# Start-up loads, first accumulation step and RMS-norm statistic matmuls of the fused block

A Trainium2 kernel in Tile, reviewed for correctness before it was run.

## The reference

~~~python
import math
import jax, jax.numpy as jnp
from jax import lax
import numpy as np
D_MODEL = 1024
BATCH = 1
SEQ = 512
DEPTH = 1
HEAD_DIM = 64
N_HEADS_DSA = 8
N_HEADS_MOBA = 8
N_IDX_HEADS = 4
IDX_DIM = 64
DSA_TOPK = 256
MOBA_BLOCK = 256
MOBA_TOPK = 3
N_BUCKETS = 32
MAX_DISTANCE = 128
D_FF = 2816
Q_BLOCK = 128
MOBA_Q_CHUNK = 32
EPS = 1e-6
W_DSA = N_HEADS_DSA * HEAD_DIM
W_MOBA = N_HEADS_MOBA * HEAD_DIM
W_IDX_Q = N_IDX_HEADS * IDX_DIM
SPLIT_SIZES = (W_DSA, W_DSA, W_DSA, W_MOBA, W_MOBA, W_MOBA, W_IDX_Q, IDX_DIM, N_IDX_HEADS, 2 * D_MODEL)
SPLIT_POINTS = tuple(int(v) for v in np.cumsum(SPLIT_SIZES)[:-1])
D_IN = int(sum(SPLIT_SIZES))
kernel_name = 'hybrid_dsa_moba_gated_macaron'
def rmsnorm(x, g):
    xf = x.astype(jnp.float32)
    y = xf * lax.rsqrt(jnp.mean(xf * xf, axis=-1, keepdims=True) + EPS)
    return (y * g.astype(jnp.float32)).astype(x.dtype)
def swiglu(x, w_gu, w_down):
    gate, up = jnp.split(x @ w_gu, 2, axis=-1)
    return (jax.nn.silu(gate) * up) @ w_down
def t5_bucket(dist):
    max_exact = N_BUCKETS // 2
    d = jnp.maximum(dist, 0)
    df = jnp.maximum(d, 1).astype(jnp.float32)
    large = max_exact + (jnp.log(df / max_exact) / math.log(MAX_DISTANCE / max_exact)
                         * (N_BUCKETS - max_exact)).astype(jnp.int32)
    large = jnp.minimum(large, N_BUCKETS - 1)
    return jnp.where(d < max_exact, d, large)
def dsa_attention(q, k, v, q_idx, k_idx, w_idx, bias_tab):
    B, S, H, Dh = q.shape
    topk = min(DSA_TOPK, S // 4)
    scale = Dh ** -0.5
    key_pos = jnp.arange(S)
    b_ix = jnp.arange(B)[:, None, None]
    k_idx_f = k_idx.astype(jnp.float32)
    def block(i):
        t0 = i * Q_BLOCK
        qb = lax.dynamic_slice_in_dim(q, t0, Q_BLOCK, axis=1)
        qib = lax.dynamic_slice_in_dim(q_idx, t0, Q_BLOCK, axis=1).astype(jnp.float32)
        wib = lax.dynamic_slice_in_dim(w_idx, t0, Q_BLOCK, axis=1).astype(jnp.float32)
        q_pos = t0 + jnp.arange(Q_BLOCK)
        dots = jnp.einsum('bqhd,bsd->bqhs', qib, k_idx_f) * (IDX_DIM ** -0.5)
        scores = jnp.einsum('bqh,bqhs->bqs', wib, jax.nn.relu(dots))
        causal = key_pos[None, :] <= q_pos[:, None]
        scores = jnp.where(causal[None], scores, -jnp.inf)
        _, idx = lax.top_k(scores, topk)
        k_sel = k[b_ix, idx]
        v_sel = v[b_ix, idx]
        logits = jnp.einsum('bqhd,bqkhd->bqhk', qb, k_sel).astype(jnp.float32) * scale
        dist = q_pos[None, :, None] - idx
        bias = bias_tab[t5_bucket(dist)].astype(jnp.float32)
        logits = logits + jnp.transpose(bias, (0, 1, 3, 2))
        logits = jnp.where((dist >= 0)[:, :, None, :], logits, -jnp.inf)
        p = jax.nn.softmax(logits, axis=-1)
        return jnp.einsum('bqhk,bqkhd->bqhd', p.astype(v.dtype), v_sel)
    outs = lax.map(block, jnp.arange(S // Q_BLOCK))
    return jnp.transpose(outs, (1, 0, 2, 3, 4)).reshape(B, S, H * Dh)
def moba_attention(q, k, v, bias_tab):
    B, S, H, Dh = q.shape
    scale = Dh ** -0.5
    nb = -(-S // MOBA_BLOCK)
    pad = nb * MOBA_BLOCK - S
    kp = jnp.pad(k, ((0, 0), (0, pad), (0, 0), (0, 0))).reshape(B, nb, MOBA_BLOCK, H, Dh)
    vp = jnp.pad(v, ((0, 0), (0, pad), (0, 0), (0, 0))).reshape(B, nb, MOBA_BLOCK, H, Dh)
    counts = jnp.minimum(S - jnp.arange(nb) * MOBA_BLOCK, MOBA_BLOCK).astype(jnp.float32)
    k_mean = kp.astype(jnp.float32).sum(axis=2) / counts[None, :, None, None]
    kbT = jnp.transpose(kp, (0, 3, 1, 2, 4))
    vbT = jnp.transpose(vp, (0, 3, 1, 2, 4))
    n_sel = min(MOBA_TOPK, nb - 1)
    C = MOBA_Q_CHUNK
    b_ix = jnp.arange(B)[:, None, None, None]
    h_ix = jnp.arange(H)[None, None, :, None]
    h_ix5 = jnp.arange(H)[None, None, :, None, None]
    blk_ids = jnp.arange(nb)
    offs = jnp.arange(MOBA_BLOCK)
    def chunk(i):
        t0 = i * C
        qc = lax.dynamic_slice_in_dim(q, t0, C, axis=1)
        q_pos = t0 + jnp.arange(C)
        own = q_pos // MOBA_BLOCK
        own_b = jnp.broadcast_to(own[None, :, None, None], (B, C, H, 1))
        if n_sel > 0:
            gate = jnp.einsum('bqhd,bnhd->bqhn', qc.astype(jnp.float32), k_mean)
            past = blk_ids[None, :] < own[:, None]
            gate = jnp.where(past[None, :, None, :], gate, -jnp.inf)
            _, sel = lax.top_k(gate, n_sel)
            blocks = jnp.concatenate([sel, own_b], axis=-1)
            blk_valid = jnp.concatenate([sel < own[None, :, None, None],
                                         jnp.ones((B, C, H, 1), bool)], axis=-1)
        else:
            blocks = own_b
            blk_valid = jnp.ones((B, C, H, 1), bool)
        k_g = kbT[b_ix, h_ix, blocks]
        v_g = vbT[b_ix, h_ix, blocks]
        logits = jnp.einsum('bqhd,bqhjld->bqhjl', qc, k_g).astype(jnp.float32) * scale
        key_pos = blocks[..., None] * MOBA_BLOCK + offs
        dist = q_pos[None, :, None, None, None] - key_pos
        logits = logits + bias_tab[t5_bucket(dist), h_ix5].astype(jnp.float32)
        valid = (dist >= 0) & blk_valid[..., None]
        logits = jnp.where(valid, logits, -jnp.inf)
        J = blocks.shape[-1]
        p = jax.nn.softmax(logits.reshape(B, C, H, J * MOBA_BLOCK), axis=-1)
        p = p.reshape(B, C, H, J, MOBA_BLOCK).astype(v.dtype)
        return jnp.einsum('bqhjl,bqhjld->bqhd', p, v_g)
    outs = lax.map(chunk, jnp.arange(S // C))
    return jnp.transpose(outs, (1, 0, 2, 3, 4)).reshape(B, S, H * Dh)
def setup_inputs(seed: int = 0) -> dict:
    key = jax.random.key(seed)
    ks = jax.random.split(key, 20)
    f32 = jnp.float32
    L = DEPTH
    def dense(k, shape):
        return jax.random.normal(k, shape, f32) * (shape[-2] ** -0.5)
    def gain(k, shape):
        return 1.0 + 0.02 * jax.random.normal(k, shape, f32)
    return {
        'x': jax.random.normal(ks[0], (BATCH, SEQ, D_MODEL), f32),
        'ffn1_norm': gain(ks[1], (L, D_MODEL)),
        'ffn1_w_gu': dense(ks[2], (L, D_MODEL, 2 * D_FF)),
        'ffn1_w_down': dense(ks[3], (L, D_FF, D_MODEL)),
        'mix_norm': gain(ks[4], (L, D_MODEL)),
        'w_in': dense(ks[5], (L, D_MODEL, D_IN)),
        'b_gate': 0.1 * jax.random.normal(ks[6], (L, 2 * D_MODEL), f32),
        'q_norm_dsa': gain(ks[7], (L, HEAD_DIM)),
        'k_norm_dsa': gain(ks[8], (L, HEAD_DIM)),
        'q_norm_moba': gain(ks[9], (L, HEAD_DIM)),
        'k_norm_moba': gain(ks[10], (L, HEAD_DIM)),
        'w_branch_dsa': dense(ks[11], (L, W_DSA, D_MODEL)),
        'w_branch_moba': dense(ks[12], (L, W_MOBA, D_MODEL)),
        'w_out': dense(ks[13], (L, D_MODEL, D_MODEL)),
        'ffn2_norm': gain(ks[14], (L, D_MODEL)),
        'ffn2_w_gu': dense(ks[15], (L, D_MODEL, 2 * D_FF)),
        'ffn2_w_down': dense(ks[16], (L, D_FF, D_MODEL)),
        'rel_bias': 0.1 * jax.random.normal(ks[17], (N_BUCKETS, N_HEADS_DSA + N_HEADS_MOBA), f32),
    }
def reference(x, ffn1_norm, ffn1_w_gu, ffn1_w_down, mix_norm, w_in, b_gate,
              q_norm_dsa, k_norm_dsa, q_norm_moba, k_norm_moba,
              w_branch_dsa, w_branch_moba, w_out,
              ffn2_norm, ffn2_w_gu, ffn2_w_down, rel_bias):
    B, S, _ = x.shape
    bias_dsa = rel_bias[:, :N_HEADS_DSA]
    bias_moba = rel_bias[:, N_HEADS_DSA:]
    h = x
    for l in range(DEPTH):
        h = h + 0.5 * swiglu(rmsnorm(h, ffn1_norm[l]), ffn1_w_gu[l], ffn1_w_down[l])
        u = rmsnorm(h, mix_norm[l])
        qa, ka, va, qb, kb, vb, qi, ki, wi, g = jnp.split(u @ w_in[l], SPLIT_POINTS, axis=-1)
        qa = rmsnorm(qa.reshape(B, S, N_HEADS_DSA, HEAD_DIM), q_norm_dsa[l])
        ka = rmsnorm(ka.reshape(B, S, N_HEADS_DSA, HEAD_DIM), k_norm_dsa[l])
        va = va.reshape(B, S, N_HEADS_DSA, HEAD_DIM)
        qb = rmsnorm(qb.reshape(B, S, N_HEADS_MOBA, HEAD_DIM), q_norm_moba[l])
        kb = rmsnorm(kb.reshape(B, S, N_HEADS_MOBA, HEAD_DIM), k_norm_moba[l])
        vb = vb.reshape(B, S, N_HEADS_MOBA, HEAD_DIM)
        qi = qi.reshape(B, S, N_IDX_HEADS, IDX_DIM)
        wi = wi * (N_IDX_HEADS ** -0.5)
        out_a = dsa_attention(qa, ka, va, qi, ki, wi, bias_dsa)
        out_b = moba_attention(qb, kb, vb, bias_moba)
        gates = jax.nn.sigmoid((g + b_gate[l]).astype(jnp.float32)).astype(h.dtype)
        g_a, g_b = jnp.split(gates, 2, axis=-1)
        mixed = g_a * (out_a @ w_branch_dsa[l]) + g_b * (out_b @ w_branch_moba[l])
        h = h + mixed @ w_out[l]
        h = h + 0.5 * swiglu(rmsnorm(h, ffn2_norm[l]), ffn2_w_gu[l], ffn2_w_down[l])
    return h
_drawn_inputs = setup_inputs
def setup_inputs(seed=0):
    import zlib
    import numpy as np
    out = dict(_drawn_inputs(seed))
    spreads = {}
    factors = {'ffn1_norm': 4.873,
     'mix_norm': 5.413,
     'b_gate': 8.0,
     'q_norm_dsa': 8.0,
     'k_norm_dsa': 8.0,
     'q_norm_moba': 8.0,
     'k_norm_moba': 8.0,
     'ffn2_norm': 7.302,
     'rel_bias': 5.91}
    for name, (base, spread) in spreads.items():
        noise = np.random.default_rng([zlib.crc32(name.encode()), seed]).standard_normal(out[name].shape)
        drawn = base * np.exp(spread * noise) if base else spread * noise
        out[name] = __import__('jax').numpy.asarray(drawn.astype(out[name].dtype))
    for name, factor in factors.items():
        out[name] = (out[name] * factor).astype(out[name].dtype)
    return out
~~~

## The kernel before

This version passed the check below.

~~~python
import math
from contextlib import ExitStack
import numpy as np
import concourse.bass as bass
import concourse.tile as tile
from concourse import mybir
from concourse._compat import with_exitstack
from concourse.masks import make_identity
F32 = mybir.dt.float32
F32R = mybir.dt.float32r
AF = mybir.ActivationFunctionType
ALU = mybir.AluOpType
P = 128
S = 512
D = 1024
F = 2816
DH = 64
NB = 32
TOPK = 128
EPS = 1e-6
BIG = 1e30
NQ = S // P
KD = D // P
NF = F // P
TMPS, RAWS = 7, 3
AHEAD_A, AHEAD_B, GATES, GATES_B = 16, 12, 7, 3
PIN, EVERY = (0, 20, 28, 31), 2
LAG, LAG_Q = 11, 4
SPIN, HURRY = 10, 200
C_QA, C_KA, C_VA, C_QB, C_KB, C_VB, C_QI, C_KI, C_G = 0, 512, 1024, 1536, 2048, 2560, 3072, 3328, 3396
U_QA, U_KA, U_QB, U_KB, U_QI, U_KI, U_G = 0, 4, 8, 12, 16, 18, 19
NOSYNC = mybir.DependencyInfo(mybir.DependencyClass.NoSync, mybir.DependencyReason.DATA)
def f32(ap):
    return ap.bitcast(F32)
@with_exitstack
def block_kernel(ctx, tc, x, gains, wgu1, wd1, w_in, w_v, wb_a, wb_b, w_out, wgu2, wd2, rel_bias, onehot, out):
    nc = tc.nc
    def pool(name, bufs=1, **kw):
        return ctx.enter_context(tc.tile_pool(name=name, bufs=bufs, **kw))
    cp = pool("const")
    sb = pool("sb")
    ps = pool("ps", space=bass.MemoryType.PSUM)
    dr = pool("dr", space=bass.MemoryType.DRAM)
    uid = [0]
    group = {"kind": None, "ops": [], "load": None}
    def table_op(kind, *a, **k):
        def after(prior, make):
            op = make()
            for x in prior:
                tc.add_manual_dep(op.ins, x.ins.name, NOSYNC, reason="table set")
            return op
        if group["kind"] != kind:
            prior, group["kind"], group["ops"], group["load"] = group["ops"][-16:], kind, [], None
            group["load"] = after(prior, lambda: nc.scalar.preload_act_table_set(kind))
        op = after([group["load"]], lambda: nc.scalar.activation(*a, **k))
        group["ops"].append(op)
        return op
    def sigmoid(*a, **k):
        table_op("sigmoid_and_others", *a, AF.Sigmoid, **k)
    def log_exp(out, src, fn, **k):
        table_op("natural_log_exp_and_others", out, src, fn, **k)
    ctx.enter_context(tc.manual_schedule(engines={mybir.EngineType.PE}))
    def T(tag, bufs, shape=(P, S), dt=F32, p=sb):
        uid[0] += 1
        return p.tile(list(shape), dt, tag=tag, name=f"{tag}{uid[0]}", bufs=bufs)
    def tmp(dt=F32):
        return T("tmp", TMPS, (P, S), dt)
    def mmps():
        return T("mm", 3, p=ps)
    def sps():
        return T("s", 2, p=ps)
    def tps():
        return T("pt", 2, p=ps)
    def wtiles(n):
        return (T(t, b, (P, 1024), dt)[:, 0:n] for t, b, dt in (("raw", RAWS, F32), ("whi", 3, F32R), ("wlo", 3, F32R)))
    piece = [1024]
    def wsplit(raw, hi, lo, eng=nc.gpsimd):
        nc.scalar.activation(hi, raw, AF.Copy)
        if len(raw.shape) > 2 or eng is not nc.gpsimd:
            eng.tensor_sub(lo, raw, f32(hi))
            return
        for c in range(0, raw.shape[1], piece[0]):
            b = slice(c, min(c + piece[0], raw.shape[1]))
            eng.tensor_sub(lo[:, b], raw[:, b], f32(hi)[:, b])
    def wunit(src, eng=nc.gpsimd):
        raw, hi, lo = wtiles(src.shape[1])
        nc.sync.dma_start(raw, src)
        wsplit(raw, hi, lo, eng)
        return tuple(a.rearrange("p (k c) -> p k c", c=P) for a in (hi, lo))
    def mm3(pt, wh, wl, xh, xl, start, stop):
        nc.tensor.matmul(pt, wh, xh, start=start, stop=False)
        nc.tensor.matmul(pt, wh, xl, start=False, stop=False)
        nc.tensor.matmul(pt, wl, xh, start=False, stop=stop)
    def run(gen):
        for _ in gen:
            pass
    def together(gens):
        for _ in zip(*gens):
            pass
        for g in gens:
            run(g)
    def mmk(pt, w, xs):
        wh, wl = w
        n = wh.shape[1]
        for k in range(n):
            mm3(pt, wh[:, k, :], wl[:, k, :], xs[k][0], xs[k][1], k == 0, k == n - 1)
            yield
    def pair_a():
        return T("a", 16, (P, S), F32R), T("a", 16, (P, S), F32R)
    def split(dst, src):
        hi, lo = dst
        nc.scalar.activation(hi, src, AF.Copy)
        nc.vector.tensor_sub(lo, src, f32(hi))
        return dst
    HALF = (slice(0, DH), slice(DH, P))
    ident = cp.tile([P, P], F32, name="ident")
    make_identity(nc, ident)
    bd = cp.tile([P, P], F32R, name="bd")
    nc.gpsimd.memset(f32(bd), 0.0)
    nc.gpsimd.memset(f32(bd)[0:DH, 0:DH], 1.0 / DH)
    nc.gpsimd.memset(f32(bd)[DH:P, DH:P], 1.0 / DH)
    idle = tmp()[:, 0:P]
    nc.vector.memset(idle, 0.0)
    warm = T("o", 1, p=ps)
    for _ in range(SPIN):
        nc.tensor.matmul(warm[:, 0:P], idle, idle, start=True, stop=True)
    G_N1, G_MIX, G_N2, G_BG, G_QA, G_KA, G_QB, G_KB = 0, 8, 16, 24, 40, 41, 42, 43
    gT = cp.tile([P, 44], F32, name="gT")
    nc.scalar.dma_start(gT, gains)
    epst = cp.tile([P, 1], F32, name="epst")
    nc.gpsimd.memset(epst, EPS)
    gqk = cp.tile([P, 4], F32, name="gqk")
    for i, f in enumerate((-0.125, -0.5, -0.125, -0.5)):
        nc.gpsimd.tensor_scalar(gqk[:, i:i + 1], gT[:, G_QA + i:G_QA + i + 1], f, None, op0=ALU.mult)
    def blocks(a):
        return a.rearrange("p (t c) -> p t c", c=P)
    def rev(a):
        o = a[:, P - 1:P]
        return bass.AP(o.tensor, o.offset, [list(o.ap[0]), [P, NQ], [-1, P]])
    def gcol(i):
        return gT[:, i:i + 1]
    h = [cp.tile([P, S], F32, name=f"h{c}") for c in range(KD)]
    def scaled(c, g0, src):
        xh = T("x", 16, (P, S), F32R)
        xl = T("x", 16, (P, S), F32R)
        g = gcol(g0 + c)
        nc.scalar.activation(xh, src, AF.Copy, scale=g)
        nc.vector.scalar_tensor_tensor(xl, src, g, f32(xh), op0=ALU.mult, op1=ALU.subtract)
        return xh, xl
    def squares(c, ssum):
        if c == 0:
            nc.scalar.activation(ssum, h[c], AF.Square)
        else:
            sq = tmp()
            nc.scalar.activation(sq, h[c], AF.Square)
            nc.vector.tensor_add(ssum, ssum, sq)
    def norm_tile(c, g0, ssum):
        x2 = scaled(c, g0, h[c])
        squares(c, ssum)
        return x2
    def rsqrt_parts(v):
        y, b = tmp(), tmp()
        log_exp(y, v, AF.Ln, bias=epst)
        log_exp(y, y, AF.Exp, scale=-0.5)
        nc.scalar.activation(b, y, AF.Square)
        nc.vector.scalar_tensor_tensor(b, v, EPS, b, op0=ALU.add, op1=ALU.mult)
        return y, b
    def norm_r(ssum):
        p, ones = tps(), tmp()[:, 0:P]
        nc.gpsimd.memset(ones, 1.0 / D)
        nc.tensor.matmul(p, ones, ssum, start=True, stop=True)
        y, b = rsqrt_parts(p)
        r = T("R", 1)
        nc.vector.tensor_scalar(y, y, -0.5, None, op0=ALU.mult)
        nc.vector.scalar_tensor_tensor(r, b, -3.0, y, op0=ALU.add, op1=ALU.mult)
        return r
    PARTS = ((0, 8), (8, 8), (16, 6))
    whole, halves = (slice(0, S),), (slice(0, S // 2), slice(S // 2, S))
    def ffn(xs, wgu, wd, after, lead, halves=whole):
        tiles = []
        begun = [0]
        def start():
            f = begun[0]
            if f < NF:
                begun[0] += 1
                for pt, u in ((mmps(), f), (sps(), NF + f)):
                    tiles.append((pt, mmk(pt, wunit(wgu[u]), xs)))
        r = lead(tiles, start, begun)
        for f0, nf in PARTS:
            acts = []
            for f in range(f0, f0 + nf):
                if begun[0] <= f:
                    start()
                if f in hooks:
                    hooks.pop(f)()
                (pg, gg), (pu, gu) = tiles.pop(0), tiles.pop(0)
                run(gg)
                run(gu)
                g1, s, u1 = tmp(), tmp(), tmp()
                nc.vector.tensor_mul(g1, pg, r)
                sigmoid(s, g1)
                nc.vector.tensor_mul(u1, pu, r)
                nc.vector.tensor_mul(g1, g1, s)
                nc.vector.tensor_mul(u1, g1, u1)
                acts.append(split(pair_a(), u1))
            last = f0 + nf == NF
            for c in range(KD):
                w = wunit(wd[c][:, f0 * P:(f0 + nf) * P])
                for b in halves if last and c == KD - 1 else whole:
                    pd = mmps()[:, b]
                    run(mmk(pd, w, [[a[:, b] for a in x] for x in acts]))
                    nc.vector.scalar_tensor_tensor(h[c][:, b], pd, 0.5, h[c][:, b], op0=ALU.mult, op1=ALU.add)
                    if last:
                        after(c, b)
    xs1 = []
    ss1 = T("os", 1)
    def lead1(tiles, start, begun):
        ws = []
        for k in range(KD):
            nc.sync.dma_start(h[k], x[k * P:(k + 1) * P, :])
            if k % 2 == 0:
                pieces = [a.rearrange("p (k u c) -> p k u c", k=2, c=P) for a in wtiles(1024)]
            raw, hi, lo = (a[:, k % 2] for a in pieces)
            for i in range(2):
                nc.sync.dma_start(raw[:, 2 * i:2 * i + 2],
                                  wgu1[i * NF:i * NF + 2, :, k * P:(k + 1) * P].rearrange("u p c -> p u c"))
            ws.append((raw, hi, lo))
        pts = [f() for f in (mmps, mmps, sps, sps)]
        for k, (raw, hi, lo) in enumerate(ws):
            wsplit(raw, hi, lo, nc.vector)
            xs1.append(scaled(k, G_N1, h[k]))
            squares(k, ss1)
            if k == KD - 1:
                r = norm_r(ss1)
            for u, pt in enumerate(pts):
                mm3(pt, hi[:, u], lo[:, u], *xs1[k], k == 0, k == KD - 1)
        for u in (0, 2, 1, 3):
            tiles.append((pts[u], ()))
        begun[0] = 2
        start()
        return r
    tab = cp.tile([NB + 1, 16], F32, name="tab")
    nc.gpsimd.memset(tab, BIG)
    fd = dr.tile([16, 640], F32, name="fd")
    ohs = []
    def load_tables():
        nc.sync.dma_start(tab[0:NB, :], rel_bias)
        for i in range(2):
            ohs.append(tmp()[0:NB + 1, 0:320])
            nc.sync.dma_start(ohs[i], onehot[:, i * 320:(i + 1) * 320])
        nc.scalar.activation(tab[0:NB, :], tab[0:NB, :], AF.Copy, scale=-1.0)
    def make_tables():
        for i in range(2):
            p = tps()
            nc.tensor.matmul(p[0:16, 0:320], tab, ohs[i], start=True, stop=True)
            frev = tmp()[0:16, 0:320]
            nc.vector.tensor_copy(frev, p[0:16, 0:320])
            nc.sync.dma_start(fd[:, i * 320:(i + 1) * 320], frev)
    hooks = {4: load_tables, 6: make_tables}
    def bias_tile(hd):
        t = T("bias", 2)
        f0 = fd[hd:hd + 1, 0:S]
        nc.sync.dma_start(t, bass.AP(f0.tensor, f0.offset, [[1, P], [1, S]]))
        return t
    us = []
    ss2 = T("os", 1)
    ffn(xs1, wgu1, wd1, lambda c, b: us.append(norm_tile(c, G_MIX, ss2)), lead1)
    steps = [0]
    late = []
    def later(n, fn):
        late.append((steps[0] + n, fn))
    def tick():
        steps[0] += 1
        for x in [x for x in late if x[0] <= steps[0]]:
            late.remove(x)
            x[1]()
    def flush():
        while late:
            late.pop(0)[1]()
    def unit(src, xs, post, w=None):
        p = mmps()
        for _ in mmk(p, w or wunit(src), xs):
            tick()
            yield
        post(p)
    def proj(u, post):
        return unit(w_in[u], us, post)
    def ki_post(p):
        kx = tmp()
        nc.vector.tensor_mul(kx, p, r2)
        wx = tmp()
        nc.scalar.activation(blocks(wx)[DH:DH + 4], rev(kx)[DH:DH + 4], AF.Copy, scale=0.5)
        for b in HALF:
            nc.scalar.activation(ki[0][b, :], kx[0:DH, :], AF.Copy)
        for b in HALF:
            nc.vector.tensor_sub(ki[1][b, :], kx[0:DH, :], f32(ki[0])[0:DH, :])
        def tok():
            p = tps()
            for t in range(NQ):
                nc.tensor.transpose(p[:, t * 4:(t + 1) * 4], wx[DH:DH + 4, t * P:(t + 1) * P],
                                    ident[DH:DH + 4, DH:DH + 4])
            nc.vector.tensor_copy(wtok.rearrange("p t c -> p (t c)"), p[:, 0:16])
        later(9, tok)
    def qi_post(p):
        qx = tmp()
        nc.vector.tensor_mul(blocks(qx), rev(p), rev(r2))
        for e, b in enumerate(HALF):
            q = T("a", 16, (P, S), F32R)
            nc.scalar.activation(q[b, :], qx[b, :], AF.Copy)
            nc.vector.tensor_sub(q[HALF[1 - e], :], qx[b, :], f32(q)[b, :])
            qi.append(q)
    def q_post(p, gain, dst):
        sq = tmp()
        nc.scalar.activation(blocks(sq), rev(p), AF.Square)
        q = T("q", 2, (P, 2, S), F32R)
        for e, h1 in enumerate(HALF):
            h2, g = HALF[1 - e], gain[h1]
            nc.scalar.activation(blocks(q[h1, e, :]), rev(p)[h1], AF.Copy, scale=g)
            nc.vector.scalar_tensor_tensor(blocks(q[h2, e, :]), rev(p)[h1], g, blocks(f32(q)[h1, e, :]),
                                           op0=ALU.mult, op1=ALU.subtract)
        def norm():
            pv = tps()[:, 0:2 * NQ]
            for t in range(NQ):
                nc.tensor.matmul(pv[:, 2 * t:2 * t + 2], sq[:, t * P:(t + 1) * P], f32(bd)[:, 0:P:DH],
                                 start=True, stop=True)
            w, y, b, f, inv = (a for a in T("fq", 3, (P, 5, 2 * NQ)).rearrange("p n c -> n p c"))
            nc.vector.tensor_mul(w, pv, r2q[:, 1])
            log_exp(y, w, AF.Ln, bias=epst)
            log_exp(y, y, AF.Exp, scale=-0.5)
            nc.vector.scalar_tensor_tensor(b, w, EPS, y, op0=ALU.add, op1=ALU.mult)
            nc.vector.tensor_mul(b, b, y)
            nc.vector.scalar_tensor_tensor(b, b, -3.0, y, op0=ALU.add, op1=ALU.mult)
            nc.vector.scalar_tensor_tensor(f, b, -0.5, r2q[:, 0], op0=ALU.mult, op1=ALU.mult)
            nc.vector.reciprocal(inv, f)
            dst.extend([q, f, inv])
        later(LAG_Q, norm)
    lows = [cp.tile([P, 2, S], F32R, name=f"low{i}") for i in range(2)]
    for low in lows:
        for e in range(2):
            nc.gpsimd.memset(f32(low)[HALF[1 - e], e, :], 0.0)
    turns = [0, 0]
    def k_post(p, gain, dst):
        k1 = tmp()
        nc.vector.tensor_mul(k1, p, r2)
        sq = tmp()
        sh, sl = tmp(F32R), tmp(F32R)
        nc.scalar.activation(sh, k1, AF.Square)
        nc.gpsimd.tensor_mul(sq, k1, k1)
        nc.gpsimd.tensor_sub(sl, sq, f32(sh))
        def norm():
            p2 = mmps()
            nc.tensor.matmul(p2, bd, sh, start=True, stop=False)
            nc.tensor.matmul(p2, bd, sl, start=False, stop=True)
            y, b = rsqrt_parts(p2)
            nc.vector.scalar_tensor_tensor(b, b, -3.0, y, op0=ALU.add, op1=ALU.mult)
            nc.vector.tensor_mul(y, k1, b)
            k, low = T("k", 2, (P, 2, S), F32R), lows[turns[0] % 2]
            turns[0] += 1
            for e, h1 in enumerate(HALF):
                g = gain[h1]
                for h2 in HALF[e], HALF[1 - e]:
                    nc.scalar.activation(k[h2, e, :], y[h1, :], AF.Copy, scale=g)
                nc.vector.scalar_tensor_tensor(low[h1, e, :], y[h1, :], g, f32(k)[h1, e, :],
                                               op0=ALU.mult, op1=ALU.subtract)
            dst.extend([k, low])
        later(LAG, norm)
    def v_units(br, j, dsts, bank=mmps):
        vs = []
        def post(t, p):
            for e, v in enumerate(vs):
                src = p[:, e * P:(e + 1) * P].rearrange("p (e d) -> p e d", e=2)
                nc.scalar.activation(v[:, t, :, 0, :], src, AF.Copy, scale=r2T[:, t:t + 1])
                nc.vector.scalar_tensor_tensor(v[:, t, :, 1, :], src, r2T[:, t:t + 1], f32(v)[:, t, :, 0, :],
                                               op0=ALU.mult, op1=ALU.subtract)
        ws = [wunit(w_v[4 * br + 2 * j + i]) for i in range(2)]
        wh, wl = ([a.rearrange("p k c -> p (k c)").rearrange("p (k c) -> p k c", k=4)[:, k] for a in w for k in range(4)]
                  for w in zip(*ws))
        for t in range(NQ):
            if t % 2 == 0:
                p = bank()
            o = p[:, (t % 2) * 256:(t % 2 + 1) * 256]
            b = slice(t * P, (t + 1) * P)
            for k in range(KD):
                mm3(o, us[k][0][:, b], us[k][1][:, b], wh[k], wl[k], k == 0, k == KD - 1)
                if k % 2:
                    tick()
                    yield
            if t == 1:
                vs.extend(T("v", 3, (P, NQ, 2, 2, DH), F32R) for _ in dsts)
                for v, dst in zip(vs, dsts):
                    dst.append(v.rearrange("p t e s d -> p t e (s d)"))
            if t % 2:
                post(t - 1, p[:, 0:256])
                post(t, o)
    def qk_units(br, pr, q, k):
        u = (U_QA, U_QB)[br] + pr
        g = 2 * br
        return [proj(u + 4, lambda p: k_post(p, gqk[:, g + 1:g + 2], k)),
                proj(u, lambda p: q_post(p, gqk[:, g:g + 1], q))]
    ki = [T("a", 16, (P, S), F32R) for _ in range(2)]
    qi = []
    wtok = cp.tile([P, NQ, 4], F32, name="wtok")
    WOFF = (0, 0, 256, 640)
    work = cp.tile([P, 1152], F32, name="work")
    def score(qt, hd):
        W = P * (qt + 1)
        acc = work[:, WOFF[qt]:WOFF[qt] + W]
        q = qi[hd][:, qt * P:(qt + 1) * P]
        p = sps()
        nc.tensor.matmul(p[:, 0:W], q, ki[0][:, 0:W], start=True, stop=False)
        nc.tensor.matmul(p[:, 0:W], q, ki[1][:, 0:W], start=False, stop=True)
        rl = tmp()
        with tc.high_priority(HURRY):
            nc.scalar.activation(rl[:, 0:W], p[:, 0:W], AF.Relu, scale=0.125)
        wc = wtok[:, qt, hd:hd + 1]
        if hd == 0:
            nc.vector.tensor_scalar(acc, rl[:, 0:W], wc, None, op0=ALU.mult)
        else:
            nc.vector.scalar_tensor_tensor(acc, rl[:, 0:W], wc, acc, op0=ALU.mult, op1=ALU.add)
        if hd == 3:
            dg = acc[:, qt * P:W]
            nc.gpsimd.affine_select(out=dg, in_=dg, pattern=[[-1, P]], compare_op=ALU.is_ge, fill=-3e38,
                                    base=P - 1, channel_multiplier=-1)
    def topk(qt):
        W = P * (qt + 1)
        acc = work[:, WOFF[qt]:WOFF[qt] + W]
        for i in range(TOPK // 8):
            m8 = T("m8", 4, (P, 8))
            op = nc.vector.max(out=m8, in_=acc)
            if i == 0:
                tc.add_manual_dep(op.ins, sums[PIN[qt]].ins.name, NOSYNC, reason="after the attention's own steps")
            nc.vector.match_replace(out=acc, in_to_replace=m8, in_values=acc, imm_value=-2e38)
        nc.vector.tensor_scalar(acc, acc, -2e38, BIG, op0=ALU.not_equal, op1=ALU.mult)
    PTW = 1664
    pts = [[cp.tile([P, PTW], F32R, name=f"pt{i}{j}") for j in range(2)] for i in range(2)]
    for i in range(2):
        for j in range(2):
            nc.gpsimd.memset(f32(pts[i][j])[:, 1408:1536], 0.0)
    sums = {}
    recips = [cp.tile([P, P], F32, name=f"recip{i}") for i in range(2)]
    rows_d = [dr.tile([8, P], F32, name=f"row{i}") for i in range(2)]
    for r1 in recips:
        nc.gpsimd.memset(r1, 0.0)
    def attention(br, pairs, outs, extra):
        sel = br == 0
        bias, prob, tms, osum, tot, inv_s = {}, {}, {}, {}, {}, {}
        def table(hd):
            if hd < 8:
                bias[hd] = bias_tile(br * 8 + hd)
        def rows(qt):
            return T(f"l{qt}", 1, (P, P * (qt + 1)))
        def addend(i):
            if i < 32:
                hd, qt = divmod(i, 4)
                W = P * (qt + 1)
                inv = pairs[hd // 2][0][2][:, 2 * qt + hd % 2:2 * qt + hd % 2 + 1]
                tms[i] = rows(qt)
                b = bias[hd][:, S - W:S]
                if sel and qt:
                    nc.vector.scalar_tensor_tensor(tms[i], b, inv, work[:, WOFF[qt]:WOFF[qt] + W],
                                                   op0=ALU.mult, op1=ALU.add)
                else:
                    nc.gpsimd.tensor_scalar(tms[i], b, inv, 1.0, op0=ALU.mult, op1=ALU.mult)
        def logits(i):
            if i >= 32:
                return
            hd, qt = divmod(i, 4)
            if qt == 1:
                table(hd + 1)
            e = hd % 2
            (q, f, _), (k, kl), _ = pairs[hd // 2]
            W = P * (qt + 1)
            N = max(W, 256)
            p = sps()
            qb = q[:, e, qt * P:(qt + 1) * P]
            nc.tensor.matmul(p[:, 0:N], qb, k[:, e, 0:N], start=True, stop=False)
            nc.tensor.matmul(p[:, 0:N], qb, kl[:, e, 0:N], start=False, stop=True)
            addend(i + 1)
            pe = tms.pop(i)
            st = T("st", 8, (P, 4))
            if i % 8 == 0:
                tot[hd // 2] = T("tot", 2, (P, 8))
            s1 = tot[hd // 2][:, i % 8:i % 8 + 1]
            with tc.high_priority(HURRY):
                sums[i] = nc.vector.tensor_tensor_reduce(
                    out=pe, in0=p[:, 0:W], in1=pe, scale=f[:, 2 * qt + e:2 * qt + e + 1], scalar=3e38, op0=ALU.add, op1=ALU.min, accum_out=st[:, 0:1])
                log_exp(pe, pe, AF.Exp, bias=st[:, 0:1], scale=-1.0, accum_out=s1)
            prob[i] = pe
        def norms(pr):
            r1 = recips[turns[1] % 2]
            row = rows_d[turns[1] % 2]
            turns[1] += 1
            nc.vector.reciprocal(r1[:, 0:8], tot.pop(pr))
            p = tps()
            nc.tensor.transpose(p[:, 0:P], r1, ident)
            o = p[0:8, P - 1:P]
            rw = T("rw", 2, (8, P))
            nc.scalar.activation(rw, bass.AP(o.tensor, o.offset, [list(o.ap[0]), [-1, P]]), AF.Copy)
            nc.sync.dma_start(row, rw)
            rb = inv_s[pr] = T("rb", 2)
            for e in range(2):
                a = row[4 * e:4 * e + 1, :]
                nc.sync.dma_start(rb[HALF[e], :], bass.AP(a.tensor, a.offset, [[0, DH], [1, S]]))
        def turn(i):
            hd, qt = divmod(i, 4)
            pe = prob.pop(i)
            pp = tps()
            for kt in range(qt + 1):
                nc.tensor.transpose(pp[:, kt * P:(kt + 1) * P], pe[:, kt * P:(kt + 1) * P], ident)
            def dst(a):
                o = a[:, qt * P + P - 1:qt * P + P]
                return bass.AP(o.tensor, o.offset, [list(o.ap[0]), [384, qt + 1], [-1, P]])
            src = pp[:, 0:(qt + 1) * P].rearrange("p (k c) -> p k c", c=P)
            pth, ptl = pts[hd % 2]
            nc.scalar.activation(dst(pth), src, AF.Copy)
            nc.vector.tensor_sub(dst(ptl), src, dst(f32(pth)))
        def values(hd):
            e = hd % 2
            v = pairs[hd // 2][2][0]
            pth, ptl = pts[hd % 2]
            po = T("o", 1, p=ps)
            for kt in range(NQ):
                q0 = min(kt, 2) * P
                c = 384 * kt + q0
                nc.tensor.matmul(po[:, q0:S], v[:, kt, e, :], pth[:, c:c + S - q0], start=kt == 0, stop=False)
                nc.tensor.matmul(po[:, q0:S], v[:, kt, e, :], ptl[:, c:c + S - q0], start=False, stop=kt == NQ - 1)
            if e == 0:
                osum[0] = T("os", 1)
            ot = tmp()
            with tc.high_priority(HURRY):
                nc.scalar.activation(ot[0:DH, :], po[DH:P, :], AF.Copy)
                nc.vector.tensor_add(osum[0][e * DH:(e + 1) * DH, :], po[0:DH, :], ot[0:DH, :])
            if e == 1:
                eng = nc.vector if sel and hd == 7 else nc.gpsimd
                eng.tensor_mul(osum[0], osum[0], inv_s.pop(hd // 2))
                outs.append(split(pair_a(), osum[0]))
        table(0)
        addend(0)
        logits(0)
        yield 2
        logits(1)
        yield 1
        for i in range(32):
            logits(i + 2)
            yield 1
            turn(i)
            if i % 8 == 6:
                norms(i // 8)
            yield 1
            if i % 4 == 1 and i > 4:
                values(i // 4 - 1)
            if extra and i % EVERY == 0:
                extra.pop(0)()
            yield 1
        yield 3
        values(7)
    def weave(att, filler, ahead):
        for _ in range(ahead):
            next(filler, None)
        for n in att:
            for _ in range(n):
                next(filler, None)
    def chain(units):
        for u in units:
            yield from u
    wide = []
    def gate(gi, keep):
        def post(p):
            if gi in (3, 4):
                g1 = T("g", 2)
            elif gi in (5, 6):
                if gi == 5:
                    wide.append(T("q", 2, (P, 2, S)))
                g1 = wide[0][:, gi - 5, :]
            else:
                g1 = tmp()
            nc.vector.tensor_mul(g1, p, r2)
            keep[gi] = g1
        return proj(U_G + gi, post)
    def branch(wb, c, o, post, w=None):
        return unit(wb[c], o, post, w)
    def opened(gi):
        g1 = gates.pop(gi)
        sigmoid(g1, g1, bias=gcol(G_BG + gi))
        return g1
    moba, dsa = ([([], [], []) for _ in range(4)] for _ in range(2))
    def qk(br, pr):
        return qk_units(br, pr, *(dsa, moba)[br][pr][0:2])
    def vv(br, j, **kw):
        return v_units(br, j, [a[2] for a in (dsa, moba)[br][2 * j:2 * j + 2]], **kw)
    piece[0] = 256
    ps3 = [mmps() for _ in range(2)]
    together([mmk(p, wunit(w_in[U_QB + 4 * i]), us) for i, p in enumerate(ps3)])
    v0 = vv(1, 0, bank=sps)
    next(v0)
    r2 = norm_r(ss2)
    for _ in range(6):
        next(v0)
    p = tps()
    r2r = tmp()
    nc.scalar.activation(blocks(r2r)[0:1], rev(r2)[0:1], AF.Copy)
    for i, a in enumerate((r2, r2r)):
        for t in range(NQ):
            nc.tensor.transpose(p[:, i * NQ + t:i * NQ + t + 1], a[0:1, t * P:(t + 1) * P], ident[0:1, 0:1])
    r2T = cp.tile([P, NQ], F32, name="r2T")
    nc.vector.tensor_copy(r2T, p[:, 0:NQ])
    r2q = cp.tile([P, 2, 2 * NQ], F32, name="r2q")
    for e in range(2):
        nc.vector.tensor_copy(r2q[:, 0, e:2 * NQ:2], p[:, NQ:2 * NQ])
    nc.vector.tensor_mul(r2q[:, 1], r2q[:, 0], r2q[:, 0])
    q_post(ps3[0], gqk[:, 2:3], moba[0][0])
    k_post(ps3[1], gqk[:, 3:4], moba[0][1])
    run(v0)
    for u, post in ((U_KI, ki_post), (U_QI, qi_post), (U_QI + 1, qi_post)):
        run(proj(u, post))
    ob, oa = [], []
    extra = [lambda qt=qt, hd=hd: score(qt, hd) for qt in range(1, NQ) for hd in range(4)]
    gates = {}
    fill = chain(qk(1, 1) + qk(1, 2) + [vv(1, 1)] + qk(1, 3) + [gate(KD + c, gates) for c in range(GATES_B)]
                 + qk(0, 0) + [vv(0, 0)])
    weave(attention(1, moba, ob, extra), fill, AHEAD_B)
    run(fill)
    for qt in range(1, NQ):
        topk(qt)
    mixb = [T("a", 16) for _ in range(KD)]
    for c in range(KD):
        if c + GATES_B < KD:
            run(gate(KD + c + GATES_B, gates))
        g1 = opened(KD + c)
        run(branch(wb_b, c, ob, lambda p: nc.vector.tensor_mul(mixb[c], p, g1)))
    fill = chain(qk(0, 1) + qk(0, 2) + [vv(0, 1)] + qk(0, 3) + [gate(c, gates) for c in range(GATES)])
    weave(attention(0, dsa, oa, []), fill, AHEAD_A)
    run(fill)
    flush()
    mixed = []
    ahead = [wb_a[c] for c in range(KD)] + [w_out[c] for c in range(2)]
    ready = []
    def fetch():
        if ahead:
            ready.append(wunit(ahead.pop(0), nc.vector))
    for c in range(GATES, KD):
        run(gate(c, gates))
    for _ in range(2):
        fetch()
    for c in range(KD):
        g1 = opened(c)
        ma = tmp()
        w = ready.pop(0)
        run(branch(wb_a, c, oa, lambda p: nc.vector.tensor_mul(ma, p, g1), w))
        fetch()
        nc.vector.tensor_add(ma, ma, mixb[c])
        if c < 3:
            m = T("kqk"[c], 2, (P, 2, S), F32R)
            dst = m[:, 0, :], m[:, 1, :]
        else:
            dst = pair_a()
        mixed.append(split(dst, ma))
    ss3 = T("os", 1)
    xs2 = []
    def wout_post(c, p):
        nc.vector.tensor_add(h[c], p, h[c])
        xs2.append(norm_tile(c, G_N2, ss3))
    ps2 = [mmps() for _ in range(2)]
    together([mmk(p, w, mixed) for p, w in zip(ps2, ready)])
    for c, p in enumerate(ps2):
        wout_post(c, p)
    for c in range(2, KD):
        run(unit(w_out[c], mixed, lambda p: wout_post(c, p)))
    piece[0] = 1024
    def lead2(tiles, start, begun):
        start()
        together([t[1] for t in tiles])
        start()
        next(tiles[2][1])
        return norm_r(ss3)
    def emit(c, b):
        nc.sync.dma_start(out[c * P:(c + 1) * P, b], h[c][:, b])
    ffn(xs2, wgu2, wd2, emit, lead2, halves)
def _onehot():
    i = np.arange(640)
    d = 511 - i
    df = np.maximum(d, 1).astype(np.float32)
    large = 16 + (np.log(df / np.float32(16)) / np.float32(math.log(8)) * np.float32(16)).astype(np.int32)
    b = np.where(d < 16, d, np.minimum(large, NB - 1))
    b = np.where(d < 0, NB, b)
    return (np.arange(NB + 1)[:, None] == b[None, :]).astype(np.float32)
def _units(w, cols=None, n=P):
    cols = range(0, w.shape[1], n) if cols is None else cols
    return np.stack([w[:, c:c + n].reshape(-1, P, n).transpose(1, 0, 2).reshape(P, -1) for c in cols])
def kernel(**inputs):
    import concourse.bacc as bacc
    from concourse.bass_utils import run_bass_kernel_spmd
    nc = bacc.Bacc("TRN2", target_bir_lowering=False, num_devices=1, dynamic_dma_scratch_size=1024)
    arrays, args = {}, []
    def add(name, a):
        a = np.ascontiguousarray(a)
        arrays[f"in_{name}_dram"] = a
        args.append(nc.dram_tensor(f"in_{name}_dram", a.shape, mybir.dt.from_np(a.dtype), kind="ExternalInput").ap())
    w = {n: np.asarray(a)[0] for n, a in inputs.items() if n != "rel_bias"}
    gains = [w[n].reshape(-1, P) for n in ("ffn1_norm", "mix_norm", "ffn2_norm", "b_gate")]
    gains += [np.tile(w[n], 2)[None] for n in ("q_norm_dsa", "k_norm_dsa", "q_norm_moba", "k_norm_moba")]
    add("x", w["x"].T)
    add("gains", np.concatenate(gains).T)
    add("ffn1_w_gu", _units(w["ffn1_w_gu"]))
    add("ffn1_w_down", _units(w["ffn1_w_down"]))
    add("w_in", _units(w["w_in"], [c + P * i for c, n in ((C_QA, 4), (C_KA, 4), (C_QB, 4), (C_KB, 4), (C_QI, 2),
                                                          (C_KI, 1), (C_G, 16)) for i in range(n)]))
    add("w_v", np.concatenate([_units(w["w_in"][r:r + S], [c], 256) for c0 in (C_VA, C_VB) for c in (c0, c0 + 256)
                               for r in (0, S)]))
    for name in ("w_branch_dsa", "w_branch_moba", "w_out", "ffn2_w_gu", "ffn2_w_down"):
        add(name, _units(w[name]))
    add("rel_bias", inputs["rel_bias"])
    add("onehot", _onehot())
    o = nc.dram_tensor("out_0_dram", (D, S), F32, kind="ExternalOutput").ap()
    with tile.TileContext(nc) as tc:
        block_kernel(tc, *args, o)
    r = run_bass_kernel_spmd(nc, [arrays], core_ids=[0])
    return np.ascontiguousarray(r.results[0]["out_0_dram"].T)[None]
~~~

## The change

The change shortens the stalls around the three RMS norms and the kernel's start. The first two activation tiles load on the scalar queue beside the weights, the first weight split runs on the vector engine, and the first contraction step issues its matmuls pass by pass over four banks. The mean-of-squares matmul becomes two float32r matmuls over a high/low split against a constant `ones` tile, and it is placed later among ready matmuls so that the tensor engine does not wait for it. The third FFN unit takes a free transpose bank in place of a busy one.

~~~diff
--- before.py
+++ after.py
@@ -118,16 +118,21 @@
     bd = cp.tile([P, P], F32R, name="bd")
     nc.gpsimd.memset(f32(bd), 0.0)
     nc.gpsimd.memset(f32(bd)[0:DH, 0:DH], 1.0 / DH)
     nc.gpsimd.memset(f32(bd)[DH:P, DH:P], 1.0 / DH)
+    ones = cp.tile([P, P], F32R, name="ones")
+    nc.gpsimd.memset(f32(ones), 1.0 / D)
     idle = tmp()[:, 0:P]
     nc.vector.memset(idle, 0.0)
     warm = T("o", 1, p=ps)
     for _ in range(SPIN):
         nc.tensor.matmul(warm[:, 0:P], idle, idle, start=True, stop=True)
     G_N1, G_MIX, G_N2, G_BG, G_QA, G_KA, G_QB, G_KB = 0, 8, 16, 24, 40, 41, 42, 43
     gT = cp.tile([P, 44], F32, name="gT")
+    h = [cp.tile([P, S], F32, name=f"h{c}") for c in range(KD)]
+    nc.scalar.dma_start(h[0], x[0:P, :])
     nc.scalar.dma_start(gT, gains)
+    nc.scalar.dma_start(h[1], x[P:2 * P, :])
     epst = cp.tile([P, 1], F32, name="epst")
     nc.gpsimd.memset(epst, EPS)
     gqk = cp.tile([P, 4], F32, name="gqk")
     for i, f in enumerate((-0.125, -0.5, -0.125, -0.5)):
@@ -138,9 +143,8 @@
         o = a[:, P - 1:P]
         return bass.AP(o.tensor, o.offset, [list(o.ap[0]), [P, NQ], [-1, P]])
     def gcol(i):
         return gT[:, i:i + 1]
-    h = [cp.tile([P, S], F32, name=f"h{c}") for c in range(KD)]
     def scaled(c, g0, src):
         xh = T("x", 16, (P, S), F32R)
         xl = T("x", 16, (P, S), F32R)
         g = gcol(g0 + c)
@@ -165,11 +169,12 @@
         nc.scalar.activation(b, y, AF.Square)
         nc.vector.scalar_tensor_tensor(b, v, EPS, b, op0=ALU.add, op1=ALU.mult)
         return y, b
     def norm_r(ssum):
-        p, ones = tps(), tmp()[:, 0:P]
-        nc.gpsimd.memset(ones, 1.0 / D)
-        nc.tensor.matmul(p, ones, ssum, start=True, stop=True)
+        p = tps()
+        sh, sl = split((tmp(F32R), tmp(F32R)), ssum)
+        nc.tensor.matmul(p, ones, sh, start=True, stop=False)
+        nc.tensor.matmul(p, ones, sl, start=False, stop=True)
         y, b = rsqrt_parts(p)
         r = T("R", 1)
         nc.vector.tensor_scalar(y, y, -0.5, None, op0=ALU.mult)
         nc.vector.scalar_tensor_tensor(r, b, -3.0, y, op0=ALU.add, op1=ALU.mult)
@@ -178,13 +183,13 @@
     whole, halves = (slice(0, S),), (slice(0, S // 2), slice(S // 2, S))
     def ffn(xs, wgu, wd, after, lead, halves=whole):
         tiles = []
         begun = [0]
-        def start():
+        def start(bank=sps):
             f = begun[0]
             if f < NF:
                 begun[0] += 1
-                for pt, u in ((mmps(), f), (sps(), NF + f)):
+                for pt, u in ((mmps(), f), (bank(), NF + f)):
                     tiles.append((pt, mmk(pt, wunit(wgu[u]), xs)))
         r = lead(tiles, start, begun)
         for f0, nf in PARTS:
             acts = []
@@ -216,9 +221,10 @@
     ss1 = T("os", 1)
     def lead1(tiles, start, begun):
         ws = []
         for k in range(KD):
-            nc.sync.dma_start(h[k], x[k * P:(k + 1) * P, :])
+            if k > 1:
+                nc.sync.dma_start(h[k], x[k * P:(k + 1) * P, :])
             if k % 2 == 0:
                 pieces = [a.rearrange("p (k u c) -> p k u c", k=2, c=P) for a in wtiles(1024)]
             raw, hi, lo = (a[:, k % 2] for a in pieces)
             for i in range(2):
@@ -226,19 +232,28 @@
                                   wgu1[i * NF:i * NF + 2, :, k * P:(k + 1) * P].rearrange("u p c -> p u c"))
             ws.append((raw, hi, lo))
         pts = [f() for f in (mmps, mmps, sps, sps)]
         for k, (raw, hi, lo) in enumerate(ws):
-            wsplit(raw, hi, lo, nc.vector)
+            if k == 0:
+                nc.vector.tensor_copy(hi, raw)
+                nc.vector.tensor_sub(lo, raw, f32(hi))
+            else:
+                wsplit(raw, hi, lo, nc.vector)
             xs1.append(scaled(k, G_N1, h[k]))
             squares(k, ss1)
-            if k == KD - 1:
-                r = norm_r(ss1)
+            if k == 0:
+                for w, a in ((hi, xs1[0][0]), (hi, xs1[0][1]), (lo, xs1[0][0])):
+                    for u, pt in enumerate(pts):
+                        nc.tensor.matmul(pt, w[:, u], a, start=w is hi and a is xs1[0][0], stop=False)
+                continue
             for u, pt in enumerate(pts):
-                mm3(pt, hi[:, u], lo[:, u], *xs1[k], k == 0, k == KD - 1)
+                if k == KD - 1 and u == 2:
+                    r = norm_r(ss1)
+                mm3(pt, hi[:, u], lo[:, u], *xs1[k], False, k == KD - 1)
         for u in (0, 2, 1, 3):
             tiles.append((pts[u], ()))
         begun[0] = 2
-        start()
+        start(tps)
         return r
     tab = cp.tile([NB + 1, 16], F32, name="tab")
     nc.gpsimd.memset(tab, BIG)
     fd = dr.tile([16, 640], F32, name="fd")
@@ -591,11 +606,12 @@
     piece[0] = 256
     ps3 = [mmps() for _ in range(2)]
     together([mmk(p, wunit(w_in[U_QB + 4 * i]), us) for i, p in enumerate(ps3)])
     v0 = vv(1, 0, bank=sps)
-    next(v0)
+    for _ in range(2):
+        next(v0)
     r2 = norm_r(ss2)
-    for _ in range(6):
+    for _ in range(5):
         next(v0)
     p = tps()
     r2r = tmp()
     nc.scalar.activation(blocks(r2r)[0:1], rev(r2)[0:1], AF.Copy)
@@ -670,9 +686,10 @@
     def lead2(tiles, start, begun):
         start()
         together([t[1] for t in tiles])
         start()
-        next(tiles[2][1])
+        for _ in range(2):
+            next(tiles[2][1])
         return norm_r(ss3)
     def emit(c, b):
         nc.sync.dma_start(out[c * P:(c + 1) * P, b], h[c][:, b])
     ffn(xs2, wgu2, wd2, emit, lead2, halves)
~~~

## The check

The check is the build for the chip, then a run in the instruction-level simulator with its race detector on. The run must end, and the outputs must be finite and agree with the reference within bounds. The ways it can end:

A. it passes
B. a data race: two accesses to the same memory (SBUF, PSUM or DRAM) that nothing orders, a PSUM bank conflict among them
C. a semaphore race: a wait that different increments can meet, or an increment or clear that is not ordered with a wait and can change what the wait sees
D. deadlock or hang: instructions wait on each other for ever, whether the build finds the cycle, the simulator stops, or the run times out
E. NaN or inf turns up in an output or on the way
F. wrong values: finite, but they differ from the reference by more than the check allows
G. a read of memory that was never written or still holds another tile's data, or an access out of bounds
H. the build refuses the kernel: no space, an operand or instruction that the hardware rules do not allow, or a check of the builder such as low-precision accumulation
I. the chip stops the program with an error

## The review, before the run

**SBUF space.** This is the tightest resource. `ones` adds 512 bytes per partition to the const pool.
- With tiles padded to 32 bytes, const comes to 58,848 bytes. The main items are `h` 16,384, `pts` 26,624, `lows` 8,192 and `work` 4,608.
- Pool `sb` comes to 168,864 bytes. The main items are `a` and `x` at 32,768 each, the three weight tags at 12,288 each, `tmp` 14,336 and `v` 12,288.
- The total is 227,712. The Trainium skill's SBUF page gives 224 KiB active, and `dynamic_dma_scratch_size=1024` should leave 228,352. About 640 bytes remain, where there were 1,152. A few builder constants fit, but a hidden reserve of more than 640 bytes would not.

**PSUM banks.** The tags are mm 3, s 2, pt 2 and o 1, which is eight.
- `lead1` holds two mm and both s banks. `norm_r` takes one pt, and `start(tps)` takes the third mm and the second pt.
- The next pt users are in `make_tables` at f=6. By then the `norm_r` tile has been read by `rsqrt_parts`, and unit 2's tile by `tensor_mul(u1, pu, r)`. No circular wait appears.

**Accumulation flags at k=0.** The start flag is `w is hi and a is xs1[0][0]`.
- Pass one (hi, xh) gives True. Pass two has `a` as xl and gives False. Pass three has `w` as lo and gives False.
- Each of the four tiles fills its own 2 KiB bank, so one start cannot clear another group's bits.
- Later steps pass `False`, and stop comes at k=7. All 24 products per bank remain: 3 at k=0 and 21 afterwards.
- The `continue` comes after `scaled` and `squares`, so `xs1` and `ss1` still receive tile 0.

**PE order.** The PE is scheduled manually.
- At k=7 `norm_r(ss1)` comes at u==2, after `squares(7)` in the code. Its matmuls need only `ss1`, `ones` and two `tmp` tiles. None of these needs a later PE instruction.
- `r` is assigned before `return r`.
- In `lead2` the generator has eight steps, and two are consumed before `norm_r(ss3)`.

**The `v0` generator.** It is advanced 2+5 times instead of 1+6, so still seven. Each t yields four times, so the seventh yield is at t=1, k=5. That is before `post`, which needs `r2T`. `r2T` is written before `run(v0)`.

**`tmp` slots (7).** `norm_r` now uses sh, sl, y and b, where it used ones, y and b.
- At r2 the sequence continues with `r2r`, the q square and the k tiles. Each norm temporary dies without needing a later one.
- At ss1 and ss3 no long-lived `tmp` is held: `ohs` loads at f=4, and the `tmp` gates are consumed before `lead2`. Four tiles fit.

**`os` and `R` (one buffer each).** `ssum` is now released by the two `split` readers rather than by a matmul. ss2 and ss3 are first written after that. `R` is reused after its readers, as before.

**Loads.** `h[0]` and `h[1]` come only from `nc.scalar.dma_start`, and the sync loop skips them with `if k > 1`. Each tile is loaded once, and Tile orders its readers. `h` is defined before every use.

**dtypes.** `ones` is memset through `f32(ones)` and then used as float32r, exactly as `bd` is. `tensor_copy(hi, raw)` writes float32r from the vector engine, which already writes float32r in `tensor_sub(lo, ...)`. The following subtraction reads the resulting `hi`, so the split is consistent. Shapes are [P,4,128] on both sides.

**Numerics.** 1/1024 is a power of two, so it is exact. The hi/lo pair carries nearly full fp32 precision of the sum, the same method as in `k_post`. Summing the first step pass by pass keeps the same order within each bank.

**Races.** Tile generates all semaphores, and the change adds no manual dependency. The table-group chain keeps a consistent order.

**Least trusted place:** the extra 512 bytes of `ones` in an almost full SBUF. The vector-engine rounding into float32r comes second.

Chances: A 88%, B 1%, C 1%, D 3%, E 0.5%, F 2%, G 0.5%, H 3.5%, I 0.5%.

Forecast: A

## The result

The version passed the check. It also gave the right result on a Trainium2 chip.

## Which parts matter

Each of these was run through the same check:

- the change without its part at lines 129 to 142 (from `nc.scalar.dma_start(gT, gains)`) of the kernel before: read memory that it had not written, or went out of bounds ("RuntimeError: Attempt to read data for sbuf tensor h0_101 (id: 13) accessed memory that's uninitialized")
- the change without its part at lines 186 to 220 (from `for pt, u in ((mmps(), f), (sps(), NF + f)):`) of the kernel before: passed the check

## Why

**Loads of `h[0]` and `h[1]`.** The change adds `nc.scalar.dma_start(h[0], x[0:P, :])` and the matching line for `h[1]`, and it guards the old load with `if k > 1:`. The guard depends on the early loads. The run without the part at lines 129 to 142 kept the guard and lost the early loads. It stopped with "Attempt to read data for sbuf tensor h0_101 (id: 13) accessed memory that's uninitialized". With both present, each tile is loaded once and Tile orders its readers.

The reverse omission is harmless. The run without the part at lines 186 to 220 restored the unconditional sync load, so both tiles were loaded twice with the same data, and it passed. The guard therefore saves two transfers and is not needed for the values.

**Bank of the third FFN unit.** That same run put `sps()` back in place of `bank()`, while `start(tps)` still passed its argument. It passed, so the transpose bank is a scheduling choice. `start` loads and splits the weights at once through `wunit`, but its matmuls wait in the lazy generator from `mmk`. The slot is taken at the first matmul, which comes in code order after the earlier units are consumed.

**First contraction step.** The flag `start=w is hi and a is xs1[0][0]` is true for one pass in three. Each of the four tiles has its own bank, so one start cannot clear another group's bits. The order within a bank is hi·xh, hi·xl, lo·xh, the same as in `mm3`, and later steps pass `False`.

Two slips would break it (not run). A start on the second pass would discard hi·xh. A freshly sliced operand in the identity test would leave no start at all, so the bank's earlier bits would decide whether old data is added.

**The statistic matmul.** `split((tmp(F32R), tmp(F32R)), ssum)` feeds a start matmul and a stop matmul into one bank. The `ones` tile is filled once through `f32(ones)`, and 1/1024 is exact. `k_post` already used this two-part form with `bd` in the version that passed.

At step 7 of `lead1`, `norm_r(ss1)` is called at `u == 2`. `squares(k, ss1)` for that step is earlier in the code. The two open accumulations stay in other banks, because `norm_r` uses a `pt` tile.

**The `v0` count.** Two steps plus five equal the former one plus six. Each `t` yields at k = 1, 3, 5 and 7, so the seventh step pauses at t = 1, k = 5. `post` reads `r2T`, which is assigned before `run(v0)`. Nine steps would enter `post` before the name exists; eight would still stop short of it (neither was run).

**Space.** The build accepted the kernel, so the extra 512 bytes per partition fit. The review counts 227,712 bytes used of an inferred 228,352.

**Not settled.** No run isolates the `ones` split, the vector-engine rounding in `nc.vector.tensor_copy(hi, raw)`, the pass-by-pass step or the moved `norm_r` calls. Their safety rests on the code and on the whole version passing. The exact SBUF margin is not printed, and no timing is shown.

## On a chip

The chip gave the right result, so the doubt left by the simulator is closed for that run and those inputs. The Trainium skill's PSUM page says that written-bits persist from earlier kernels on the core; the code does not depend on them here, because each accumulation that the change touches opens with a start matmul, and no other group is open in its bank. Nothing shown covers other inputs or the speed.

## The review in hindsight

The forecast was right. The deciding steps were the flag table for the first contraction step, the count of seven generator steps up to t = 1, k = 5, and the byte count that left about 640 bytes of SBUF after `ones`. The sentence on loads, "the sync loop skips them with `if k > 1`", named the pair of edits; the first run later showed that the guard needs the early loads.

One statement is loose. "`start(tps)` takes the third mm and the second pt" reads as if the banks were taken at that call. `mmk` is a generator, and a tile gets its slot at its first write, so the banks are taken when unit 2 is run. The conclusion is unaffected, and the run that put `sps()` back passed as well.

The check of the `tmp` slots was thin: "Each norm temporary dies without needing a later one" is asserted without naming the last reader of `sh`, `sl`, `y` and `b`.

## What to carry to other kernels

When a load moves out of a loop, check that the guard in the loop and the new load cover exactly the same tiles: a guard without its load is a read of unwritten memory, while a duplicate load of the same data passed here. When accumulating matmuls are reordered, write out the start flag for every pass and bank, and confirm that each group with a bank to itself gets exactly one start, on its first matmul; where groups share a bank and a 32-partition quadrant of it, check also that no start falls while another group there is open. The Trainium skill's PSUM page says that a misplaced start gives wrong numbers with no error, so make such a count and compare with a reference.
